# A change to a kernel

A Trainium2 kernel in raw Bass. Each change is traced through the code before it is run; then its result is given, and at the end why.

## The inputs

From the reference program:

~~~python
D_MODEL = 1024
BATCH = 1
SEQ = 256
DEPTH = 2
GRID_W = 64
CTX_LEN = 256
EPS = 1e-6
M_HEADS = 4
M_DH = D_MODEL // M_HEADS
M_WIDTH = M_HEADS * M_DH
M_CHUNK = 128
A_HEADS = 8
A_DH = D_MODEL // (2 * A_HEADS)
A_WIDTH = A_HEADS * 2 * A_DH
Q_BLOCK = 128
ROPE_BASE = 10000.0
H_WIDTH = D_MODEL
H_EMB = 33
H_FFN = 64
H_DECAY_MIN_PCT = 0.3
H_DECAY_MAX_PCT = 1.5
SHORT_CONV = 3
N_EXPERTS = 32
N_GROUPS = 4
TOPK_GROUPS = 1
TOP_K = 2
D_EXPERT = 512
MOE_BLOCK = 128
IN_SPLITS = (M_WIDTH, M_WIDTH, M_WIDTH, M_WIDTH, 4 * M_HEADS,
             A_WIDTH, A_WIDTH, A_WIDTH,
             H_WIDTH, H_WIDTH, H_WIDTH,
             3 * D_MODEL)
D_IN = sum(IN_SPLITS)
kernel_name = 'hybrid_mlstm_diffattn_hyena_moe_dit'
~~~

The reference program's inputs, by name, type and shape:

~~~text
x: float32 [1, 256, 1024]
c: float32 [1, 1024]
ctx: float32 [1, 256, 1024]
c_ctx: float32 [1024]
mod_w: float32 [2, 1024, 6144]
mod_b: float32 [2, 6144]
norm1_g: float32 [2, 1024]
norm2_g: float32 [2, 1024]
w_in: float32 [2, 1024, 13328]
merge_b: float32 [2, 3072]
m_conv_w: float32 [2, 3, 2048]
m_conv_b: float32 [2, 2048]
m_gate_b: float32 [2, 16]
m_norm_g: float32 [2, 256]
a_qnorm_g: float32 [2, 64]
a_knorm_g: float32 [2, 64]
a_lambda: float32 [2, 4, 64]
a_subln_g: float32 [2, 128]
h_conv_w: float32 [2, 3, 3072]
h_conv_b: float32 [2, 3072]
h_ffn_w1: float32 [2, 33, 64]
h_ffn_b1: float32 [2, 64]
h_ffn_w2: float32 [2, 64, 64]
h_ffn_b2: float32 [2, 64]
h_ffn_w3: float32 [2, 64, 2048]
h_freq: float32 [2, 64]
h_decay: float32 [2, 2048]
h_bias: float32 [2, 1024]
w_br_m: float32 [2, 1024, 1024]
w_br_a: float32 [2, 1024, 1024]
w_br_h: float32 [2, 1024, 1024]
w_out: float32 [2, 1024, 1024]
router_w: float32 [1024, 32]
router_b: float32 [32]
e_w1: float32 [2, 32, 1024, 512]
e_w3: float32 [2, 32, 1024, 512]
e_w2: float32 [2, 32, 512, 1024]
~~~

## The kernel

This version passes the check below. Parts that the changes do not touch are left out, as marked.

~~~python
import math
from contextlib import ExitStack, contextmanager
import numpy as np
import concourse.bass as bass
from concourse import mybir
P = 128
D = 1024
KC = D // P
SEQ = 256
NTOK = 2 * SEQ
DEPTH = 2
EPS = 1e-6
M_HEADS, M_DH = 4, 256
A_HEADS, A_DH = 8, 64
N_EXP, N_GRP, D_EXP, TOP_K = 32, 4, 512, 2
# ... lines 16 to 18 left out
SLOT = 128
# ... lines 20 to 57 left out
    def hand_over(self, sp, i, sem):
        sp.wait_ge(self.sems[i], self.counts[i])
        sp.sem_inc(sem, 16)
# ... lines 61 to 82 left out
        self.A = A
LEFT, PARITY = [], [0]
@contextmanager
def stage(nc, *names):
    PARITY[0] = 1 - PARITY[0]
    sems = [nc.alloc_semaphore(f"{name}_{PARITY[0]}") for name in names]
    yield sems
    for s in LEFT:
        nc.release_semaphore(s)
    LEFT[:] = sems
# ... lines 93 to 98 left out
def accumulate(pe, out, lhs, rhs, n):
    for k in range(n):
        last = pe.matmul(out, lhs(k), rhs(k), start=(k == 0), stop=(k == n - 1))
    return last
# ... lines 103 to 109 left out
def split_accumulate(pe, out, lhs, rhs, n, before=None):
# ... lines 111 to 116 left out
        last = pe.matmul(out, l_hi, r_lo, start=False, stop=(k == n - 1))
# ... lines 118 to 144 left out
    t0, ns = spans(l)
# ... lines 146 to 148 left out
    w_hi, w_lo = gate_weights(K, branch, s)
# ... lines 150 to 152 left out
        last = pe.matmul(out, w_hi[:, k, :], K.Hlo[:, k, t0:], start=False, stop=(k == KC - 1))
# ... lines 154 to 178 left out
    for dst, src in filter_consts(K, 0)[:4]:
        K.first.issue(sp, 9, dst, src)
    for dst, src in ((K.cols, K.A["d_cols"]), (K.modb, K.A["d_modb"])):
# ... lines 182 to 185 left out
    for dst, src in filter_consts(K, 0)[4:]:
# ... lines 187 to 193 left out
    for dst, src in constants:
        K.first.issue(sp, 6, dst, src)
def filter_consts(K, l):
    A = K.A
# ... lines 198 to 202 left out
    first = l == 0
# ... lines 204 to 210 left out
        zT, w1, w2, neg_t, w3, delta, _ = (dst for dst, _ in filter_consts(K, l))
# ... lines 212 to 225 left out
        cT, th = (K.f(kib, KC * 2).rearrange("p (k s) -> p k s", s=2) for kib in (163, 163.25))
# ... lines 227 to 229 left out
        K.mix_ahead = following = Ahead(nc, f"hyena{l}")
# ... lines 231 to 454 left out
    t0, ns = spans(l)
    nt = ns * SEQ
# ... lines 457 to 462 left out
        K.merge_ahead = ahead = Ahead(nc, f"merge{l}2")
# ... lines 464 to 480 left out
        back = K.ps[:, 6, 0:nt]
# ... lines 482 to 503 left out
            def turn(u, s):
                pe.wait_ge(z_ready, u + 1)
                pe.wait_ge(z_copied, u)
                for q in range(2 * ns):
                    last = pe.transpose(turned[:, q * P:q * P + P], z[s][:, q * P:q * P + P], K.ident)
                last.then_inc(z_turned, 1)
# ... lines 510 to 525 left out
            def step(u, s, first=False):
                project(u + 1, 1 - s, 0, None if first else u - 1)
                if not first:
                    synthesise(u - 1)
                project(u + 1, 1 - s, 1, u)
                turn(u, s)
                project(u + 1, 1 - s, 2, u)
                analyse(u)
# ... lines 534 to 581 left out
            def step(u, s, first=False, weights=True):
                if not first:
                    descale(u - 1)
                for j in range(3):
                    if j == 2:
                        copy_z(u)
                    centre(u + 1, 1 - s, j)
                    if weights:
                        weight(u + 2, s, j)
# ... lines 591 to 650 left out
            def step(u, s, first=False, weights=True):
                ch = Chain(v, chain, 3 if first else u * CHAIN + 2)
                if not first:
                    output(ch, u - 1, 1 - s)
                for j in range(3):
                    convolve(ch, u + 1, 1 - s, j)
                    if weights:
                        weight(u + 2, s, j)
                if not weights:
                    split_ahead(v, K, 2, ahead, 0)
                mix(ch, u, s)
                assert first or ch.n == CHAIN, ch.n
# ... lines 663 to 677 left out
def stage_merge(nc, K, l, branch, first):
    t0, ns = spans(l)
    nt = ns * SEQ
    order = {2: 0, 1: 1, 0: 2}[branch]
    with stage(nc, "tile_in0", "tile_in1", "cond_in", "cond_tanh", "cond_ready", "mod_in0", "mod_in1", "modulated", "mod_step", "first_rounded", "gate_split", "w_rounded", "w_split", "y_rounded", "y_split", "projected", "tanh_done", "gated",
# ... lines 683 to 688 left out
        K.mix_ahead = following = Ahead(nc, f"mix{l}{branch}")
# ... lines 690 to 694 left out
        GW = [gate_weights(K, branch, s) for s in range(2)]
# ... lines 696 to 698 left out
        th = [K.f((104 if branch else 194) + 2 * s, nt) for s in range(2)]
        bank = lambda s, j: gate_bank(branch, s) + j
# ... lines 701 to 899 left out
def stage_out(nc, K, l):
    t0, ns = spans(l)
    nt = ns * SEQ
    with stage(nc, "tile_in0", "tile_in1", "projected", "added", "squared", "summed", "w_rounded", "w_split", "y_rounded",
               "y_split") as (tile_in0, tile_in1, projected, added, squared, summed, w_rounded, w_split, y_rounded,
# ... lines 905 to 908 left out
        W = [halves(K, 168, 176, KC * 256, KC), halves(K, 88, 96, KC * 256, KC)]
# ... lines 910 to 988 left out
def stage_attention(nc, K, l):
    t0, ns = spans(l)
    nt = ns * SEQ
# ... lines 992 to 994 left out
    names = ("consts_in", "tile_in0", "tile_in1", "lam_step", "lam_sum", "q_projected", "k_projected", "v_projected",
             "squared", "v_copied", "summed", "rooted", "normed", "rotated", "roped", "scored", "maxed", "exped",
             "weighted", "turned", "copied", "mixed", "o_squared", "o_summed", "o_rooted", "unit_out", "chain", "acts",
             "q_split", "zeroed", "root_logs", "o_logs", "w_rounded", "w_split", "vt_copied", "v_turned")
    with stage(nc, *names) as (consts_in, tile_in0, tile_in1, lam_step, lam_sum, q_projected, k_projected, v_projected,
# ... lines 1000 to 1004 left out
        K.merge_ahead = ahead = Ahead(nc, f"merge{l}1")
        values_ahead = K.mix_ahead
        W = [halves(K, 160 + 8 * j, 164 + 8 * j, KC * P, KC) for j in range(3)]
# ... lines 1008 to 1089 left out
            def turn(u, n):
                pe.wait_ge(weighted, u * nq + n + 1)
                pe.wait_ge(copied, u * nq + n)
                for b in range(qtiles[n][1] // P):
                    last = pe.transpose(K.ps[:, 6, b * P:b * P + P], w[n % 2][:, b * P:b * P + P], K.ident)
                last.then_inc(turned, 1)
# ... lines 1096 to 1106 left out
            def step(u, s, first=False, more=True):
                v = (lambda *ks: project_v(u + 1, ks)) if more else (lambda *ks: None)
                q, k = (lambda *ks: project(u + 1, 0, ks, q_projected), lambda *ks: project(u + 1, 1, ks, k_projected)) if more else (
                    lambda *ks: None, lambda *ks: None)
                sums(u)
                if not first:
                    o_sums(u - 1)
                v(0, 1, 2, 3)
                rotate(u, s)
                v(4, 5, 6, 7)
                score(u, s, 0)
                pieces = [lambda: q(0, 1, 2, 3), lambda: q(4, 5, 6, 7), lambda: k(0, 1, 2, 3), lambda: k(4, 5, 6, 7)]
                for n in range(nq):
                    pieces[n]()
                    if not more and n < 2:
                        gate_products(pe, K, l, 1, ahead, 0, range(4 * n, 4 * n + 4))
                    if n == nq - 1:
                        for piece in pieces[nq:]:
                            piece()
                    else:
                        score(u, s, n + 1)
                    turn(u, n)
                    if n == 0 and more:
                        turn_v(u + 1)
                mix(u, s)
# ... lines 1132 to 1251 left out
        def _(v):
# ... lines 1253 to 1278 left out
            def unit(u, s, first=False, then=True, last=False):
# ... lines 1280 to 1286 left out
                for j in range(2):
# ... lines 1288 to 1293 left out
                    else:
                        for c in range(2):
                            part = slice(c * A_DH, c * A_DH + A_DH)
# ... lines 1297 to 1339 left out
def stage_mlstm(nc, K, l):
    t0, ns = spans(l)
    nt = ns * SEQ
# ... lines 1343 to 1348 left out
    with stage(nc, *names) as (raw_in0, raw_in1, w_rounded, w_split, qk_projected, centred, tapped, tanhed, qk_ready, v_projected,
# ... lines 1350 to 1353 left out
        raw_in = [raw_in0, raw_in1]
# ... lines 1355 to 1360 left out
        first = [t0, t0, 0, 0]
        th = K.f(194, NTOK)
        V = K.f(127, 4 * 257).rearrange("p (t d) -> p t d", t=4)
        U = [K.f(105 + 2 * i, NTOK) for i in range(2)]
        W = [K.f(109 + 8 * i, 4 * NTOK).rearrange("p (b t) -> p b t", b=4) for i in range(2)]
        den = K.f(125, 16)
        K.merge_ahead = ahead = Ahead(nc, f"merge{l}0")
        gates_ahead = K.mix_ahead
        sel = K.f(154, 8 * P).rearrange("p (r m) -> p r m", r=8)
        g, mag, low, E_all, A_all, M_all, B_all, zero_all = (K.f(109 + 2 * i, NTOK) for i in range(8))
        B, A, M, E, zero = (a[0:36, :] for a in (B_all, A_all, M_all, E_all, zero_all))
# ... lines 1372 to 1405 left out
        def _(pe):
# ... lines 1407 to 1424 left out
            def project_qk(h):
                for j in range(4):
# ... lines 1427 to 1432 left out
                    w_hi, w_lo = granule(h, j)
# ... lines 1434 to 1448 left out
            def project_o(h):
                for c in range(2):
                    w_hi, w_lo = granule(h, 6 + c)
# ... lines 1452 to 1465 left out
            def mix(h):
                for n, (t, d) in enumerate(outs):
# ... lines 1468 to 1471 left out
                    src = sources(t, d)
                    bank = K.ps[:, 4 + n % 4, 0:257]
                    accumulate(pe, bank, lambda i: W[d][:, src[i], t * P:t * P + P], lambda i: V[:, src[i], :],
                               len(src)).then_inc(summed, 1)
            def turn(h):
                pe.wait_ge(scaled, h * NT + NT)
                pe.wait_ge(tapped, min(h + 2, LAST) * 4 + 2)
                pe.wait_ge(unit_out, 2 * h)
                for c in range(2):
                    for i, t in enumerate(tiles):
                        last = pe.transpose(K.ps[:, turn_bank(h) + c, i * P:i * P + P], K.hs[:, t, h, c * P:c * P + P], K.ident)
                    last.then_inc(turned, 1)
# ... lines 1484 to 1506 left out
        def _(act):
# ... lines 1508 to 1521 left out
            def prepare(h):
                def centre(j):
# ... lines 1524 to 1527 left out
                    act.activation(qk[j][:, j % 2, first[j]:], K.ps[:, j, first[j]:], ACT.Identity,
                                   scale=K.cols[:, l, bass.ds(col, 1)],
# ... lines 1530 to 1553 left out
            def gate(h):
                for c in range(2):
                    act.wait_ge(o_projected, h * 2 + (c + 1))
                    act.activation(K.og[:, h * 2 + c, t0:], K.ps[:, o_bank(h) + c, t0:], ACT.Tanh, scale=0.5).then_inc(o_tanhed, 1)
                    weights_after(h, 5 + c)
                weights_after(h, 7)
# ... lines 1560 to 1615 left out
        def _(v):
# ... lines 1617 to 1654 left out
            def prepare(h, which):
                for j in which:
# ... lines 1657 to 1660 left out
                    src = K.ps[:, j, first[j]:].rearrange("p (s t) -> p s t", s=n)
# ... lines 1662 to 1674 left out
            def scale(h):
# ... lines 1676 to 1678 left out
            def gate(h):
                for c in range(2):
                    v.wait_ge(o_tanhed, h * 2 + (c + 1))
                    og = K.og[:, h * 2 + c, t0:]
                    v.tensor_scalar(og, og, 0.5, 0.5, ALU.mult, ALU.add).then_inc(o_ready, 1)
# ... lines 1684 to 1776 left out
def expert_tiles(K, l, e, s):
    up = lambda kib: K.f(kib, KC * D_EXP).rearrange("p (k f) -> p k f", k=KC)
    down = lambda kib: K.f(kib, 4 * D).rearrange("p (f d) -> p f d", f=4)
    places = (up(104 + 48 * s), up(120 + 48 * s), down(136 + 48 * s))
    return [(dst, K.A[w][l, bass.ds(e, 1)].rearrange("a p (k f) -> p (a k) f", k=k))
            for dst, w, k in zip(places, ("e_w1", "e_w3", "e_w2"), (KC, KC, 4))]
def stage_moe(nc, K, l):
    t0, ns = spans(l)
    nt = ns * SEQ
    T = nt // P
# ... lines 1787 to 1837 stand in the diff
            rstd = K.f(198, NTOK)[:, t0:NTOK]
            h_hi, h_lo = (K.r(kib, T * D).rearrange("p (t d) -> p t d", t=T) for kib in (152, 70))
            oh = K.r(168, T * A).rearrange("p (t n) -> p t n", t=T)
            early_turns, late_turns = [*range(T, 2 * T)][:3] + [*range(T)], [*range(T, 2 * T)][3:]
# ... lines 1842 to 1854 left out
            wsum = K.f(191.75, T)
            cnt, cum, start, nb, cumb, ovr, le = (K.f(192 + 0.125 * i, 32) for i in range(7))
            zero32 = K.f(193, 32)
            eb = K.f(193.25, 8)
# ... lines 1859 to 1867 stand in the diff
            def _(pe):
                keep_busy(pe, K, 3, 7 if ns == 2 else 4)
                pe.wait_ge(consts_in, 16)
                for k in range(KC):
                    pe.wait_ge(normed, (k + 1) * ns)
# ... lines 1873 to 1875 left out
                last.then_inc(logits, 1)
                def turn(n):
                    i, hf = n % T, n // T
                    for c in range(4):
                        k = 4 * hf + c
                        last = pe.transpose(turn_bank(n)[:, c * P:c * P + P], K.H[:, k, t0 + i * P:t0 + i * P + P], K.ident)
                    last.then_inc(h_turned, 1)
                for n in early_turns:
                    if n == 0:
                        pe.wait_ge(exped, 1)
                    turn(n)
                pe.wait_ge(routed, 1)
# ... lines 1888 to 1942 left out
            def _(v):
                ch = Chain(v, chain)
                def do(ins):
                    ch.then(ins)
                    ch.wait()
# ... lines 1948 to 1988 left out
                def rest(n):
                    v.wait_ge(h_copied, turns.index(n) + 1)
                    i, d = place(n)
                    remainder(v, h_lo[:, i, d], turn_bank(n), h_hi[:, i, d]).then_inc(h_split, 1)
                for n in range(T):
                    rest(n)
                v.wait_ge(counted, 1)
                do(v.tensor_copy(cnt, K.ps[:, 3, T * 32:T * 32 + 32]))
                do(v.tensor_tensor_scan(cum, cnt, zero32, 0.0, ALU.add, ALU.add))
                do(v.tensor_tensor(start, cum, cnt, ALU.subtract))
# ... lines 1999 to 2003 left out
                for c in range(A // 512):
                    at = slice(c * 512, c * 512 + 512)
                    for i in range(T):
                        do(v.tensor_scalar(oh[:, i, at], slot_iota[:, at], dest[:, i, 0:1], None, ALU.is_equal))
                        v.scalar_tensor_tensor(out=oh[:, i, at], in0=slot_iota[:, at], scalar=dest[:, i, 1:2], in1=oh[:, i, at].bitcast(F32),
                                               op0=ALU.is_equal, op1=ALU.add).then_inc(onehot, 1)
                    if c == 0:
# ... lines 2011 to 2028 stand in the diff
                v.tensor_scalar(eb[:, 1:2], eb[:, 1:2], float(A), None, ALU.add).then_inc(starts_ready, 1)
                do(v.tensor_copy(ints[:, START:START + 32], start[0:1, :]))
                do(v.tensor_copy(ints[:, OVER_N:OVER_N + 1], cumb[0:1, N_EXP - 1:N_EXP]))
                v.wait_ge(starts_turned, 1)
                do(v.tensor_copy(ints[:, OVER_E:OVER_E + 16], K.ps[0:1, 0, P:P + 16]))
                do(v.tensor_copy(ints[:, OVER_S:OVER_S + 16], K.ps[0:1, 0, 2 * P:2 * P + 16]))
                v.wait_ge(onehot, T * A // 512)
        with nc.Block() as block:
            number = lambda eng: eng.value_load(ints[0:1, OVER_N:OVER_N + 1], min_val=0, max_val=n_over)
            @block.sync
            def _(sp):
                n = number(sp)
                with sp.Fori(0, n_over) as b:
                    with sp.If(n > b):
                        e = sp.value_load(ints[0:1, bass.ds(b + OVER_E, 1)], min_val=0, max_val=N_EXP - 1)
                        for (dst, src), used, landed in zip(expert_tiles(K, l, e, 1), (o_half, o_up, o_down), (o_in1, o_in3, o_in2)):
                            sp.wait_ge(used, b)
                            sp.dma_start(dst, src).then_inc(landed, 16)
            @block.vector
            def _(v):
                n = number(v)
                with v.Fori(0, n_over) as b:
# ... lines 2051 to 2064 stand in the diff
                with pe.Fori(0, n_over) as b:
# ... lines 2066 to 2265 stand in the diff
            rows = K.f(48, 4 * nt).rearrange("p (r t) -> p r t", r=4)
            diag = K.f(56, 4 * nt).rearrange("p (r t n) -> p r t n", r=4, t=T)
            slot_of, w_first, w_second, w_slot = (K.f(64 + 0.25 * n, SC) for n in range(4))
            junk = [K.f(66 - 10 * n, nt) for n in range(2)]
            banks = 6
            @block.sync
            def _(sp):
                if l + 1 < DEPTH:
                    for dst, src in filter_consts(K, l + 1):
                        K.early.issue(sp, 3, dst, src)
            @block.vector
            def _(v):
                for c in range(SC):
                    v.tensor_scalar(slot_of[:, c:c + 1], K.pidx, float(c * P), None, ALU.add).then_inc(slots_ready, 1)
                for r, cols in enumerate((dest[:, :, 0:1], dest[:, :, 1:2], wsel[:, :, 0:1], wsel[:, :, 1:2])):
                    v.tensor_tensor(diag[:, r], K.ident.rearrange("p (a n) -> p a n", a=1).to_broadcast([P, T, P]), cols.to_broadcast([P, T, P]),
                                    ALU.mult).then_inc(diags, 1)
                v.wait_ge(slots_ready, SC)
                v.wait_ge(rows_copied, 4)
                def weigh(c):
                    v.wait_ge(w_ready, c)
                    for j, w in enumerate((w_first, w_second)):
                        v.scalar_tensor_tensor(out=junk[j], in0=rows[:, j, :], scalar=slot_of[:, c:c + 1], in1=rows[:, 2 + j, :], op0=ALU.is_equal,
                                               op1=ALU.mult, accum_out=w[:, c:c + 1]).then_inc(combine_step, 1)
                    v.wait_ge(combine_step, 3 * c + 2)
# ... lines 2291 to 2312 left out
            def _(pe):
# ... lines 2314 to 2316 left out
                def turn(c):
                    for hf in range(2):
                        n = 2 * c + hf
                        if n >= 2:
                            pe.wait_ge(y_split, n - 1)
                        for k in range(4):
                            last = pe.transpose(K.ps[:, n % 2, k * P:k * P + P], ys[:, 4 * hf + k, c * P:c * P + P], K.ident)
                        last.then_inc(y_turned, 1)
# ... lines 2325 to 2344 left out
            def _(act):
# ... lines 2346 to 2348 left out
                for n in range(2 * SC):
                    act.wait_ge(y_turned, n + 1)
                    act.wait_ge(w_ready, n // 2 + 1)
                    act.activation(y_hi[:, n // 2, n % 2 * 512:n % 2 * 512 + 512], K.ps[:, n % 2, :], ACT.Copy,
                                   scale=w_slot[:, n // 2:n // 2 + 1]).then_inc(y_rounded, 1)
# ... lines 2354 to 2360 left out
def build(nc, A):
    K = Core(A)
    LEFT.clear()
    with ExitStack() as ctx:
        sb = lambda n, s, d=F32: ctx.enter_context(nc.sbuf_tensor(n, s, d))
        arena_at = -(-nc.sbuf_base // 32) * 32
        low, high = sb("low_arena", [P, CUT * 256]), sb("high_arena", [P, (200 - CUT) * 256])
# ... lines 2368 to 2376 left out
        K.f, K.r = place, rounded_at
        K.i = lambda kib, n: place(kib, n).bitcast(I32)
        K.ring = lambda s, n=3072: place(64 + 12 * s, n)
        chunked = lambda kib: K.f(kib, KC * NTOK).rearrange("p (k t) -> p k t", k=KC)
        K.X, K.H, K.Y, K.YB = chunked(0), chunked(16), chunked(32), chunked(48)
        K.dft = K.f(172, 4 * 2 * SEQ).rearrange("p (c t n) -> p c t n", c=4, t=2)
        K.spec = K.f(180, 2 * 2 * D).rearrange("p (c f n) -> p c f n", c=2, f=2)
        K.neg_m = K.f(132, 8 * NTOK).rearrange("p (r t) -> p r t", r=8)
        K.gate_cols = K.f(148, 2 * 4 * 36).rearrange("p (j t r) -> p j t r", j=2, t=4)
        K.masks = K.f(150, 2 * 2 * SEQ).rearrange("p (d b t) -> p d b t", d=2, b=2)
        K.hs = K.f(154, 4 * D).rearrange("p (t h c) -> p t h c", t=4, h=M_HEADS)
        K.og = K.YB
        K.Hhi, K.Hlo = (K.r(kib, KC * NTOK).rearrange("p (k t) -> p k t", k=KC) for kib in (16, 88))
        ident = sb("ident", [P, P]); K.ident = ident[:, :]
# ... lines 2391 to 2393 left out
        before = sb("before", [P, P]); K.before = before[:, :]
# ... lines 2395 to 2402 left out
        pidx = sb("pidx", [P, 1]); K.pidx = pidx[:, :]
        route = sb("route", [P, 16]); K.route = route[:, :]
        ints = sb("ints", [1, 96], I32); K.ints = ints[:, :]
        lam4 = sb("lam4", [A_DH, DEPTH * 4]); K.lam4 = lam4[:, :].rearrange("p (l n) -> p l n", l=DEPTH)
        ps = ctx.enter_context(nc.psum_tensor("ps", [P, 8, 512], F32))
        K.ps = ps[:, :, :]
        K.early = Early(nc, 4)
        K.first = Transfers(nc, "first_in", 10)
# ... lines 2411 to 2463 left out
    A = {"d_" + k: v for k, v in tables().items()}
# ... lines 2465 to 2490 left out
        for row, src in ((0, 0), (32, 8), (64, 4), (96, 12)):
# ... lines 2492 to 2519 left out
        A[name] = g[name].reshape(DEPTH, N_EXP, chunks, P, -1).transpose(0, 1, 3, 2, 4).reshape(DEPTH, N_EXP, P, -1)
# ... lines 2521 to 2534 left out
~~~

## The check

Each version is built for the chip and then run in the instruction-level simulator with its race detector on. The run must end, and the outputs must be finite and agree with the reference within bounds. A version can fail by a data race, a semaphore race, a deadlock, NaN or inf, wrong values, a read of memory that it has not written, or a refusal by the build. The simulator fills memory that was never written with NaN and refuses most reads of bytes that still belong to an earlier tile.

## Change 1, to the kernel above

~~~diff
--- before.py
+++ after.py
@@ -1787,51 +1787,66 @@
     A = TOP_K * nt
     SC = A // P
     S = SLOT // 2
-    SO = SLOT
+    HF = D_EXP // 2
     n_over = (A - 1) // (S + 1)
-    names = ("rooted", "scaled", "normed", "h_split", "slots_ready", "rows_made", "rows_copied", "diags", "w_ready", "pt_ready", "y_rounded", "y_split", "consts_in", "w2_in0", "w2_in1", "logits", "exped", "routed", "counted", "h_turned",
+    names = ("rooted", "scaled", "normed", "h_split", "slots_ready", "rows_made", "rows_copied", "diags", "w_ready", "pt_ready", "y_rounded", "y_split", "consts_in", "logits", "exped", "routed", "counted", "h_turned",
              "h_copied", "onehot", "gathered", "sorted_", "starts_turned", "starts_ready",
-             "o_in1", "o_in3", "o_in2", "o_half", "o_taken", "o_up", "o_tanh", "o_gated", "o_down", "o_out", "o_chain",
-             "raw_in0", "raw_in1", "raw_in2", "raw_in3", "w_rounded", "w_split", "w_used", "x_rounded", "x_split",
-             "tanh_done", "gate_step", "gated", "g_turned", "g_copied", "down_done", "stored", "half_copied", "summed",
-             "padded",
+             "o_in1", "o_in3", "o_in2", "o_taken", "o_half", "o_up", "o_tanh", "o_step", "o_gated", "o_turned", "o_copied", "o_down", "o_out", "o_back", "o_stored",
+             "quarter_in0", "quarter_in1", "quarter_in2", "quarter_in3", "quarter_in4", "quarter_in5", "quarter_in6", "quarter_in7", "w2_in0", "w2_in1",
+             "taken", "half_up", "up", "tanh_done", "gate_step", "gated", "g_turned", "g_copied", "down_done", "y_out", "y_back", "stored",
              "y_turned", "combined", "added", "combine_step", "chain")
-    with stage(nc, *names) as (rooted, scaled, normed, h_split, slots_ready, rows_made, rows_copied, diags, w_ready, pt_ready, y_rounded, y_split, consts_in, w2_in0, w2_in1, logits, exped, routed, counted, h_turned,
+    with stage(nc, *names) as (rooted, scaled, normed, h_split, slots_ready, rows_made, rows_copied, diags, w_ready, pt_ready, y_rounded, y_split, consts_in, logits, exped, routed, counted, h_turned,
                                h_copied, onehot, gathered, sorted_, starts_turned, starts_ready,
-                               o_in1, o_in3, o_in2, o_half, o_taken, o_up, o_tanh, o_gated, o_down, o_out, o_chain,
-                               raw_in0, raw_in1, raw_in2, raw_in3, w_rounded, w_split, w_used, x_rounded, x_split,
-                               tanh_done, gate_step, gated, g_turned, g_copied, down_done, stored, half_copied, summed,
-                               padded, y_turned, combined, added, combine_step, chain):
-        raw_in, w2_in = [raw_in0, raw_in1, raw_in2, raw_in3], [w2_in0, w2_in1]
+                               o_in1, o_in3, o_in2, o_taken, o_half, o_up, o_tanh, o_step, o_gated, o_turned, o_copied, o_down, o_out, o_back, o_stored,
+                               quarter_in0, quarter_in1, quarter_in2, quarter_in3, quarter_in4, quarter_in5, quarter_in6, quarter_in7, w2_in0, w2_in1,
+                               taken, half_up, up, tanh_done, gate_step, gated, g_turned, g_copied, down_done, y_out, y_back, stored,
+                               y_turned, combined, added, combine_step, chain):
+        quarter_in = [[quarter_in0, quarter_in1, quarter_in2, quarter_in3], [quarter_in4, quarter_in5, quarter_in6, quarter_in7]]
+        w2_in = [w2_in0, w2_in1]
         w1, w3, w2 = ([expert_tiles(K, l, 0, s)[i][0] for s in range(2)] for i in range(3))
-        xg = [K.f(16 + 4 * s, KC * SO).rearrange("p (k t) -> p k t", k=KC) for s in range(2)]
-        gg = [K.f(24 + 2 * s, 4 * SO) for s in range(2)]
-        th = [K.f(28 + 2 * s, 4 * SO) for s in range(2)]
+        xg = [K.f(16 + 2 * s, KC * S).rearrange("p (k t) -> p k t", k=KC) for s in range(2)]
+        th = [K.f(20 + s, HF) for s in range(2)]
+        part, g = K.f(22, HF), K.f(23, HF)
+        gT = [K.f(24 + s, HF).rearrange("p (j h t) -> p j h t", j=2, h=2) for s in range(2)]
+        y = [K.f(26 + 2 * s, D // 2) for s in range(2)]
         xs = K.f(32, KC * (A + SLOT)).rearrange("p (k t) -> p k t", k=KC)
         ys = K.f(68, KC * (A + SLOT)).rearrange("p (k t) -> p k t", k=KC)
         dest = K.route[:, 0:2 * T].rearrange("p (t j) -> p t j", j=2)
         wsel = K.route[:, 8:8 + 2 * T].rearrange("p (t j) -> p t j", j=2)
         ints = K.ints
         START, OVER_E, OVER_S, OVER_N = 0, 32, 48, 64
-        def load_quarter(sp, e, p):
+        def load_quarter(sp, e, s, p):
             k = 4 * (p % 2)
             src = K.A[("e_w1", "e_w3")[p // 2]][l, bass.ds(e, 1)].rearrange("a p (k f) -> p (a k) f", k=KC)
-            sp.dma_start((w1, w3)[p // 2][0][:, k:k + 4, :], src[:, k:k + 4, :]).then_inc(raw_in[p], 16)
+            sp.dma_start((w1, w3)[p // 2][s][:, k:k + 4, :], src[:, k:k + 4, :]).then_inc(quarter_in[s][p], 16)
         def load_down(sp, e, s):
             sp.dma_start(*expert_tiles(K, l, e, s)[2]).then_inc(w2_in[s], 16)
-        def up_products(pe, s, bank, i):
+        def raise_half(pe, s, i, ks):
             w = (w1, w3)[i][s]
+            for k in ks:
+                for h in range(2):
+                    last = pe.matmul(K.ps[h * S:h * S + S, 4 * s + i, 0:HF], xg[s][:, k, :], w[:, k, h * HF:h * HF + HF],
+                                     start=(k == 0), stop=(k == KC - 1))
+            return last
+        def turn_gated(pe, s):
+            for j in range(2):
+                last = pe.transpose(K.ps[:, 4 * s, HF + j * P:HF + j * P + P], g[:, j * P:j * P + P], K.ident)
+            return last
+        def gated_turned(s):
+            return K.ps[:, 4 * s, HF:2 * HF].rearrange("p (j h t) -> p j h t", j=2, h=2)
+        def lower(pe, s):
             for f in range(4):
-                last = accumulate(pe, K.ps[:, bank + i, f * SO:f * SO + SO], lambda k: w[:, k, f * P:f * P + P], lambda k: xg[s][:, k, :], KC)
+                for h in range(2):
+                    last = pe.matmul(K.ps[h * S:h * S + S, 4 * s + 2, :], gT[s][:, f % 2, f // 2, :], w2[s][:, f, h * 512:h * 512 + 512],
+                                     start=(f == 0), stop=(f == 3))
             return last
-        def down_products(pe, s, bank):
-            g = gg[s].rearrange("p (f t) -> p f t", f=4)
-            for d in range(KC):
-                last = accumulate(pe, K.ps[:, bank + d // 4, d % 4 * SO:d % 4 * SO + SO], lambda f: w2[s][:, f, d * P:d * P + P],
-                                  lambda f: g[:, f, :], 4)
+        def turn_back(pe, s):
+            for m in range(4):
+                last = pe.transpose(K.ps[:, 4 * s + 3, m * P:m * P + P], y[s][:, m * P:m * P + P], K.ident)
             return last
-        def outputs_of(bank):
-            return K.ps[:, bank:bank + 2, 0:4 * SO].rearrange("p b (k t) -> p b k t", k=4)
+        def keep(v, s, r):
+            return v.tensor_copy(ys[:, :, bass.ds(r, S)].rearrange("p (h m) t -> p m h t", h=2),
+                                 K.ps[:, 4 * s + 3, :].rearrange("p (m h t) -> p m h t", m=4, h=2))
         with nc.Block() as block:
             sb3 = lambda kib, n=32: K.f(kib, T * n).rearrange("p (t e) -> p t e", e=n)
             total = K.ps[:, 4, t0:NTOK]
@@ -1859,9 +1874,9 @@
             @block.sync
             def _(sp):
                 K.early.hand_over(sp, 3, consts_in)
-                K.early.hand_over(sp, 0, raw_in0)
+                K.early.hand_over(sp, 0, quarter_in[0][0])
                 for p in range(1, 4):
-                    sp.sem_inc(raw_in[p], 16)
+                    sp.sem_inc(quarter_in[0][p], 16)
                 K.early.hand_over(sp, 1, w2_in0)
                 clear_left(sp)
             @block.tensor
@@ -2011,18 +2026,18 @@
                         for n in range(T, 2 * T):
                             rest(n)
                 do(v.tensor_scalar(nb, cnt, float(S), None, ALU.is_gt))
-                for j in range(1, -(-(nt - S) // SO)):
-                    do(v.scalar_tensor_tensor(out=nb, in0=cnt, scalar=float(S + SO * j), in1=nb, op0=ALU.is_gt, op1=ALU.add))
+                for j in range(1, -(-(nt - S) // S)):
+                    do(v.scalar_tensor_tensor(out=nb, in0=cnt, scalar=float(S + S * j), in1=nb, op0=ALU.is_gt, op1=ALU.add))
                 do(v.tensor_tensor_scan(cumb, nb, zero32, 0.0, ALU.add, ALU.add))
                 do(v.tensor_tensor(ovr, cumb, nb, ALU.subtract))
-                do(v.scalar_tensor_tensor(out=ovr, in0=ovr, scalar=-float(SO), in1=start, op0=ALU.mult, op1=ALU.add))
+                do(v.scalar_tensor_tensor(out=ovr, in0=ovr, scalar=-float(S), in1=start, op0=ALU.mult, op1=ALU.add))
                 do(v.tensor_scalar(le, cumb, K.pidx, None, ALU.is_le))
                 do(v.tensor_reduce(eb[:, 0:1], le, AX.X, ALU.add))
                 do(v.tensor_scalar(eb[:, 0:1], eb[:, 0:1], float(N_EXP - 1), None, ALU.min))
                 do(v.tensor_scalar(le, K.iota, eb[:, 0:1], None, ALU.is_equal))
                 do(v.tensor_tensor(le, le, ovr, ALU.mult))
                 do(v.tensor_reduce(eb[:, 1:2], le, AX.X, ALU.add))
-                do(v.tensor_scalar(eb[:, 2:3], K.pidx, float(SO), float(S - A), ALU.mult, ALU.add))
+                do(v.tensor_scalar(eb[:, 2:3], K.pidx, float(S), float(S - A), ALU.mult, ALU.add))
                 do(v.tensor_tensor(eb[:, 1:2], eb[:, 1:2], eb[:, 2:3], ALU.add))
                 do(v.tensor_tensor(eb[:, 3:4], cumb[:, N_EXP - 1:N_EXP], K.pidx, ALU.is_gt))
                 do(v.tensor_tensor(eb[:, 1:2], eb[:, 1:2], eb[:, 3:4], ALU.mult))
@@ -2051,14 +2066,19 @@
                     with v.If(n > b):
                         r = v.value_load(ints[0:1, bass.ds(b + OVER_S, 1)], min_val=0, max_val=A)
                         v.wait_ge(o_up, b)
-                        v.tensor_copy(xg[1], xs[:, :, bass.ds(r, SO)]).then_inc(o_taken, 1)
+                        v.tensor_copy(xg[1], xs[:, :, bass.ds(r, S)]).then_inc(o_taken, 1)
                         v.wait_ge(o_tanh, b + 1)
-                        v.scalar_tensor_tensor(out=th[1], in0=th[1], scalar=1.0, in1=K.ps[:, 2, 0:4 * SO], op0=ALU.add,
-                                               op1=ALU.mult).then_inc(o_chain, 1)
-                        v.wait_ge(o_chain, b + 1)
-                        v.wait_ge(o_down, b)
-                        v.scalar_tensor_tensor(out=gg[1], in0=th[1], scalar=0.5, in1=K.ps[:, 3, 0:4 * SO], op0=ALU.mult,
+                        v.wait_ge(o_gated, b)
+                        v.scalar_tensor_tensor(out=part, in0=th[1], scalar=1.0, in1=K.ps[:, 4, 0:HF], op0=ALU.add,
+                                               op1=ALU.mult).then_inc(o_step, 1)
+                        v.wait_ge(o_step, b + 1)
+                        v.wait_ge(o_up, b + 1)
+                        v.wait_ge(o_turned, b)
+                        v.scalar_tensor_tensor(out=g, in0=part, scalar=0.5, in1=K.ps[:, 5, 0:HF], op0=ALU.mult,
                                                op1=ALU.mult).then_inc(o_gated, 1)
+                        v.wait_ge(o_back, b + 1)
+                        v.wait_ge(o_stored, b)
+                        keep(v, 1, r).then_inc(o_stored, 1)
             @block.tensor
             def _(pe):
                 n = number(pe)
@@ -2066,200 +2086,146 @@
                     with pe.If(n > b):
                         pe.wait_ge(o_in1, b * 16 + 16)
                         pe.wait_ge(o_taken, b + 1)
-                        up_products(pe, 1, 2, 0).then_inc(o_half, 1)
+                        raise_half(pe, 1, 0, range(KC)).then_inc(o_half, 1)
                         pe.wait_ge(o_in3, b * 16 + 16)
-                        up_products(pe, 1, 2, 1).then_inc(o_up, 1)
+                        raise_half(pe, 1, 1, range(KC)).then_inc(o_up, 1)
                         pe.wait_ge(o_gated, b + 1)
+                        turn_gated(pe, 1).then_inc(o_turned, 1)
+                        pe.wait_ge(o_copied, b + 1)
                         pe.wait_ge(o_in2, b * 16 + 16)
-                        pe.wait_ge(o_out, b)
-                        down_products(pe, 1, 6).then_inc(o_down, 1)
+                        lower(pe, 1).then_inc(o_down, 1)
+                        pe.wait_ge(o_out, b + 1)
+                        pe.wait_ge(o_stored, b)
+                        turn_back(pe, 1).then_inc(o_back, 1)
             @block.scalar
             def _(act):
+                act.preload_act_table(ACT.Exp)
                 n = number(act)
                 with act.Fori(0, n_over) as b:
                     with act.If(n > b):
-                        r = act.value_load(ints[0:1, bass.ds(b + OVER_S, 1)], min_val=0, max_val=A)
-                        act.wait_ge(o_up, b + 1)
-                        act.wait_ge(o_gated, b)
-                        act.activation(th[1], K.ps[:, 2, 0:4 * SO], ACT.Tanh, scale=0.5).then_inc(o_tanh, 1)
+                        act.wait_ge(o_half, b + 1)
+                        act.wait_ge(o_step, b)
+                        act.activation(th[1], K.ps[:, 4, 0:HF], ACT.Tanh, scale=0.5).then_inc(o_tanh, 1)
+                        act.wait_ge(o_turned, b + 1)
+                        act.wait_ge(o_down, b)
+                        act.activation(gT[1], gated_turned(1), ACT.Copy).then_inc(o_copied, 1)
                         act.wait_ge(o_down, b + 1)
-                        act.activation(ys[:, :, bass.ds(r, SO)].rearrange("p (b k) t -> p b k t", b=2), outputs_of(6), ACT.Copy).then_inc(o_out, 1)
+                        act.wait_ge(o_back, b)
+                        act.activation(y[1], K.ps[:, 6, :], ACT.Copy).then_inc(o_out, 1)
         with nc.Block() as block:
-            GR = KC
-            EARLY = 4
-            pair_of = lambda i: (w1, w3)[i // 4][0][:, 2 * (i % 4):2 * (i % 4) + 2, :]
-            part = lambda kib: K.r(kib, 2 * D_EXP).rearrange("p (k f) -> p k f", k=2)
-            homes = [152 + 8 * q for q in range(4)] + ([52, 60, 88, 96] if ns == 1 else [])
-            NB = len(homes)
-            PRE = range(EARLY // 2) if ns == 2 else range(EARLY)
-            MID, POST = (range(2, 4), range(0)) if ns == 2 else (range(EARLY, EARLY + 1), range(EARLY + 1, GR))
-            OWN = range(NB, GR)
-            w_hi, w_lo = [part(kib) for kib in homes], [part(kib + 4) for kib in homes]
-            x2 = K.r(16, KC * 2 * S).rearrange("p (k h t) -> p k h t", k=KC, h=2)
-            u_all = K.f(20, 2 * D_EXP).rearrange("p (i f) -> p i f", i=2)
-            u, g = u_all[0:S], u_all[:, 0, :]
-            low = K.f(24, 2 * D_EXP)[0:S, :].rearrange("p (i f) -> p i f", i=2)
-            tanh = K.f(28, D_EXP)[0:S, :]
-            gT = K.f(30, 4 * SLOT).rearrange("p (f t) -> p f t", f=4)
             @block.sync
             def _(sp):
-                def quarter(e, p):
-                    sp.wait_ge(w_split, e * GR + (2 * p + 2 - GR))
-                    load_quarter(sp, e, p)
-                def body(e, s, first=False, last=False):
-                    quarter(e + 1, 2)
-                    quarter(e + 1, 3)
-                    if not last:
-                        quarter(e + 2, 0)
-                        quarter(e + 2, 1)
-                    if not first:
-                        sp.wait_ge(down_done, e)
-                    load_down(sp, e + 1, 1 - s)
-                quarter(1, 0)
-                quarter(1, 1)
-                body(0, 0, first=True)
-                with sp.Fori(0, N_EXP // 2 - 2) as i:
-                    for s in range(1, 3):
-                        body(i * 2 + s, s % 2)
-                body(N_EXP - 3, 1)
-                body(N_EXP - 2, 0, last=True)
+                def body(e, s):
+                    sp.wait_ge(half_up, e + 1)
+                    for p in range(2):
+                        load_quarter(sp, e + 2, s, p)
+                    sp.wait_ge(up, e + 1)
+                    for p in range(2, 4):
+                        load_quarter(sp, e + 2, s, p)
+                    sp.wait_ge(down_done, e + 1)
+                    load_down(sp, e + 2, s)
+                for p in range(4):
+                    load_quarter(sp, 1, 1, p)
+                load_down(sp, 1, 1)
+                with sp.Fori(0, N_EXP // 2 - 1) as i:
+                    for s in range(2):
+                        body(i * 2 + s, s)
             @block.tensor
             def _(pe):
-                def raise_(e, first=False):
-                    pe.wait_ge(x_split, e + 1)
+                pe.sem_inc(stored, 2)
+                def raise_(e, s, i):
+                    if i == 0:
+                        pe.wait_ge(taken, e + 1)
+                    for p in range(2):
+                        pe.wait_ge(quarter_in[s][2 * i + p], (e - s) * 8 + 16)
+                        last = raise_half(pe, s, i, range(4 * p, 4 * p + 4))
+                    last.then_inc((half_up, up)[i], 1)
+                def back(e, s):
+                    pe.wait_ge(y_out, e + 1)
+                    pe.wait_ge(stored, e + 1)
+                    turn_back(pe, s).then_inc(y_back, 1)
+                def step(e, s, first=False, more=True):
+                    if more:
+                        raise_(e + 1, 1 - s, 0)
+                    pe.wait_ge(gated, e + 1)
+                    turn_gated(pe, s).then_inc(g_turned, 1)
                     if not first:
-                        pe.wait_ge(summed, e)
-                    for i in range(GR):
-                        pe.wait_ge(w_split, e * GR + (i + 1))
-                        for j in range(2):
-                            k = 2 * (i % 4) + j
-                            out = K.ps[:, i // 4, :]
-                            x = x2[:, k].rearrange("p h t -> p (h t)")
-                            pe.matmul(out, x, w_hi[i % NB][:, j, :], start=(k == 0), stop=False)
-                            last = pe.matmul(out, x, w_lo[i % NB][:, j, :], start=False, stop=(k == KC - 1))
-                        last.then_inc(w_used, 1)
-                def turn(e):
-                    pe.wait_ge(gated, e + 1)
-                    for f in range(4):
-                        last = pe.transpose(K.ps[:, 2, f * P:f * P + P], g[:, f * P:f * P + P], K.ident)
-                    last.then_inc(g_turned, 1)
-                def lower(e, s):
+                        back(e - 1, 1 - s)
+                    if more:
+                        raise_(e + 1, 1 - s, 1)
+                    pe.wait_ge(g_copied, e + 1)
                     pe.wait_ge(w2_in[s], (e - s) * 8 + 16)
-                    pe.wait_ge(g_copied, e + 1)
-                    pe.wait_ge(stored, e)
-                    for d in range(KC):
-                        last = accumulate(pe, K.ps[:, 4 + 2 * s + d // 4, d % 4 * SLOT:d % 4 * SLOT + SLOT],
-                                          lambda f: w2[s][:, f, d * P:d * P + P], lambda f: gT[:, f, :], 4)
-                    last.then_inc(down_done, 1)
-                pe.wait_ge(padded, 2)
-                raise_(0, first=True)
-                turn(0)
+                    lower(pe, s).then_inc(down_done, 1)
+                raise_(0, 0, 0)
+                raise_(0, 0, 1)
+                step(0, 0, first=True)
                 with pe.Fori(0, N_EXP // 2 - 1) as i:
-                    for s in range(2):
-                        raise_(i * 2 + (s + 1))
-                        lower(i * 2 + s, s)
-                        turn(i * 2 + (s + 1))
-                raise_(N_EXP - 1)
-                lower(N_EXP - 2, 0)
-                turn(N_EXP - 1)
-                lower(N_EXP - 1, 1)
+                    for s in range(1, 3):
+                        step(i * 2 + s, s % 2)
+                step(N_EXP - 1, 1, more=False)
+                back(N_EXP - 1, 1)
             @block.scalar
             def _(act):
-                act.preload_act_table(ACT.Exp)
-                def round_(e, i, free=True):
-                    if i % 2 == 0:
-                        act.wait_ge(raw_in[i // 2], e * 16 + 16)
-                    if free:
-                        act.wait_ge(w_used, e * GR + (i + 1 - NB))
-                    act.activation(w_hi[i % NB], pair_of(i), ACT.Copy).then_inc(w_rounded, 1)
-                def take(e):
-                    r = act.value_load(ints[0:1, bass.ds(e + START, 1)], min_val=0, max_val=A)
-                    act.activation(x2[:, :, 0, :], xs[:, :, bass.ds(r, S)], ACT.Copy).then_inc(x_rounded, 1)
-                def step(e, s, first=False, more=True):
-                    for i in OWN:
-                        round_(e, i)
+                if ns == 1:
+                    act.preload_act_table(ACT.Exp)
+                def gate(e, s):
+                    act.wait_ge(half_up, e + 1)
+                    act.activation(th[s], K.ps[:, 4 * s, 0:HF], ACT.Tanh, scale=0.5).then_inc(tanh_done, 1)
+                def step(e, s, more=True):
                     if more:
-                        for i in PRE:
-                            round_(e + 1, i)
-                    act.wait_ge(w_used, e * GR + GR)
-                    if not first:
-                        act.wait_ge(gated, e)
-                    act.activation(low, K.ps[S:2 * S, 0:2, :], ACT.Copy).then_inc(half_copied, 1)
-                    if more:
-                        take(e + 1)
-                    act.wait_ge(summed, e + 1)
-                    act.activation(tanh, u[:, 0, :], ACT.Tanh, scale=0.5).then_inc(tanh_done, 1)
-                    if ns == 2 and more:
-                        for i in MID:
-                            round_(e + 1, i)
-                    if not first:
-                        store(e - 1, 1 - s)
-                    if ns == 1 and more:
-                        for i in MID:
-                            round_(e + 1, i)
+                        gate(e + 1, 1 - s)
                     act.wait_ge(g_turned, e + 1)
-                    act.activation(gT[:, :, 0:S], K.ps[:, 2, :].rearrange("p (f t) -> p f t", f=4)[:, :, 0:S], ACT.Copy).then_inc(g_copied, 1)
-                    if more:
-                        for i in POST:
-                            round_(e + 1, i)
-                def store(e, s):
-                    r = act.value_load(ints[0:1, bass.ds(e + START, 1)], min_val=0, max_val=A)
+                    act.activation(gT[s], gated_turned(s), ACT.Copy).then_inc(g_copied, 1)
                     act.wait_ge(down_done, e + 1)
-                    act.activation(ys[:, :, bass.ds(r, S)].rearrange("p (b k) t -> p b k t", b=2),
-                                   K.ps[:, 4 + 2 * s:6 + 2 * s, :].rearrange("p b (k t) -> p b k t", k=4)[:, :, :, 0:S],
-                                   ACT.Copy).then_inc(stored, 1)
-                take(0)
-                for i in range(NB):
-                    round_(0, i, free=False)
-                step(0, 0, first=True)
+                    act.activation(y[s], K.ps[:, 4 * s + 2, :], ACT.Copy).then_inc(y_out, 1)
+                gate(0, 0)
+                step(0, 0)
                 with act.Fori(0, N_EXP // 2 - 1) as i:
                     for s in range(1, 3):
                         step(i * 2 + s, s % 2)
                 step(N_EXP - 1, 1, more=False)
-                store(N_EXP - 1, 1)
-                act.wait_ge(stored, N_EXP)
             @block.vector
             def _(v):
-                def rest(e, i):
-                    v.wait_ge(w_rounded, e * GR + (i + 1))
-                    v.tensor_tensor(w_lo[i % NB], pair_of(i), w_hi[i % NB].bitcast(F32), ALU.subtract).then_inc(w_split, 1)
-                def take(e):
+                def take(e, s):
                     r = v.value_load(ints[0:1, bass.ds(e + START, 1)], min_val=0, max_val=A)
-                    v.wait_ge(x_rounded, e + 1)
-                    v.tensor_tensor(x2[:, :, 1, :], xs[:, :, bass.ds(r, S)], x2[:, :, 0, :].bitcast(F32), ALU.subtract).then_inc(x_split, 1)
-                def step(e, s, first=False, more=True):
-                    for i in OWN:
-                        rest(e, i)
-                    if more:
-                        for i in PRE:
-                            rest(e + 1, i)
+                    v.tensor_copy(xg[s], xs[:, :, bass.ds(r, S)]).then_inc(taken, 1)
+                def half(e, s, first=False):
+                    v.wait_ge(tanh_done, e + 1)
                     if not first:
-                        v.wait_ge(g_turned, e)
-                    v.wait_ge(half_copied, e + 1)
-                    v.tensor_tensor(u, K.ps[0:S, 0:2, :], low, ALU.add).then_inc(summed, 1)
-                    if more:
-                        take(e + 1)
-                    v.wait_ge(tanh_done, e + 1)
-                    v.wait_ge(summed, e + 1)
-                    v.scalar_tensor_tensor(out=tanh, in0=tanh, scalar=1.0, in1=u[:, 0, :], op0=ALU.add,
+                        v.wait_ge(gated, e)
+                    v.scalar_tensor_tensor(out=part, in0=th[s], scalar=1.0, in1=K.ps[:, 4 * s, 0:HF], op0=ALU.add,
                                            op1=ALU.mult).then_inc(gate_step, 1)
+                def gate(e, s):
+                    v.wait_ge(up, e + 1)
                     v.wait_ge(gate_step, e + 1)
-                    v.scalar_tensor_tensor(out=u[:, 0, :], in0=tanh, scalar=0.5, in1=u[:, 1, :], op0=ALU.mult,
+                    v.scalar_tensor_tensor(out=g, in0=part, scalar=0.5, in1=K.ps[:, 4 * s + 1, 0:HF], op0=ALU.mult,
                                            op1=ALU.mult).then_inc(gated, 1)
-                    if more:
-                        for i in (*MID, *POST):
-                            rest(e + 1, i)
-                v.memset(gT, 0.0).then_inc(padded, 1)
-                v.memset(u_all, 0.0).then_inc(padded, 1)
-                v.wait_ge(padded, 2)
-                take(0)
-                for i in range(NB):
-                    rest(0, i)
+                def store(e, s):
+                    r = v.value_load(ints[0:1, bass.ds(e + START, 1)], min_val=0, max_val=A)
+                    v.wait_ge(y_back, e + 1)
+                    v.wait_ge(stored, e + 2)
+                    keep(v, s, r).then_inc(stored, 1)
+                def step(e, s, first=False, then=True):
+                    half(e + 1, 1 - s)
+                    if not first:
+                        store(e - 1, 1 - s)
+                    if then:
+                        take(e + 2, s)
+                    v.wait_ge(g_turned, e + 1)
+                    gate(e + 1, 1 - s)
+                take(0, 0)
+                take(1, 1)
+                half(0, 0, first=True)
+                gate(0, 0)
                 step(0, 0, first=True)
-                with v.Fori(0, N_EXP // 2 - 1) as i:
+                with v.Fori(0, N_EXP // 2 - 2) as i:
                     for s in range(1, 3):
                         step(i * 2 + s, s % 2)
-                step(N_EXP - 1, 1, more=False)
+                step(N_EXP - 3, 1)
+                step(N_EXP - 2, 0, then=False)
+                store(N_EXP - 2, 0)
+                store(N_EXP - 1, 1)
+                v.wait_ge(stored, N_EXP + 2)
         with nc.Block() as block:
             y_hi, y_lo = (K.r(kib, SC * D).rearrange("p (c d) -> p c d", c=SC) for kib in (104, 136))
             pt = K.r(32, SC * nt).rearrange("p (c t) -> p c t", c=SC)
~~~

### Trace

**Step 1. The diff in order.**
- Constants: `SO` goes and `HF = 256` comes. The semaphore names change (raw/w/x/padded out; quarter, `taken`, `half_up`, `up`, `y_out`, `y_back` and more `o_` names in).
- SBUF tiles at 16 to 30 KiB: `xg`, `th`, `part`, `g`, `gT`, `y`.
- Helpers: tokens become the stationary operand. Set s uses PSUM banks 4s to 4s+3.
- First block: hand-over now goes to `quarter_in[0]`. Overflow batches shrink from 128 to 64.
- Overflow block: new chain on set 1 (banks 4 to 7).
- Main block: rewritten for all four engines, with weight sets 0 and 1 double buffered.

**Step 2. Space and names.** `xg` takes 8·64·4 = 2 KiB each at 16 and 18. `th` is at 20 and 21, `part` at 22, `g` at 23, `gT` at 24 and 25 (1 KiB each), `y` at 26 and 28 (2 KiB each), ending at 30. `xs` starts at 32 and, with A = 1024, holds 8·1152·4 = 36 KiB, up to 68; `ys` runs to 104. Expert tiles occupy 104 to 152 and 152 to 200. Nothing overlaps. The names tuple and the `with` tuple agree item by item: 66 entries against 61 before. `stage` keeps the previous stage's set too, which stays below the 256 on the core, of which some are reserved, unless unseen allocations are large.

`g`, `part` and `y` are now bound at function level and read late by closures. A rebinding in lines 1842 to 1854 would matter; those lines are left out, and none printed rebinds these names before use.

**Step 3. Are 15 overflow batches still enough?** A count c needs ceil(c/64) − 1 batches, so n batches need at least 64n + 1 rows. Sixteen batches over k experts need 1024 + k rows, more than A = 1024. So 15 is the maximum, and `(A - 1) // (S + 1)` = 1023//65 = 15. For A = 512, eight need 512 + k, so 7 = 511//65. The `nb` loop runs j = 1..6 for nt = 512, with last threshold 448; a count of 512 gives 7 batches, which is right. The offset `start - S*ovr + S*b + S` follows from `float(S - A)` and the later `+A`.

Spill: a batch writes at most 63 rows past its expert. Those rows are either the first 64 of a later expert, rewritten by the main loop, or come before that expert's overflow rows. Main writes of expert e end at start+64, before the overflow rows of any later expert. The order keeps `ys` right.

**Step 4. Layouts.** `raise_half` writes `K.ps[h*S:h*S+S, 4*s+i, 0:HF]`: stationary [128,64], moving [128,256], output at partition 0 or 64. Row h·64+t, column c is feature 256h+c. `turn_gated` puts feature 256h+128j+p at partition p, column 128j+64h+t, matching `"p (j h t)"`. `lower` takes `gT[s][:, f % 2, f // 2, :]`, that is f = 2h+j: right. Its output row is h·64+t with d = 512h+col. `turn_back` chunk m yields d = 512h+128m+p, so k = 4h+m. `keep` uses `"p (h m) t -> p m h t"`, the same index. All 128 rows of `g` are written, so dropping the `padded` memsets leaves nothing unwritten.

Do the interleaved groups clear each other's bits? The h = 0 and h = 1 outputs lie in quadrants 0–1 and 2–3, and the Trainium skill's PSUM page makes zero regions per bank × quadrant, so the two `start` flags are independent. The transposes share bank 4s with the i = 0 group, but only after that group is finished and read. N = 512 fp32 fills exactly one bank.

**Step 5. Overflow trips b = 0, 1.** At b = 0: `o_taken` 1, `o_half` 1, ACT tanh, `o_step` 1, `o_up` 1, `o_gated` 1, turn, `o_copied` 1, `lower`, `o_out` 1, back, `keep`. No wait points forward. At b = 1 the raise into bank 4 comes after PE has passed `o_gated` 1 (the DVE's reads) and `o_copied` 1 (ACT's reads). Bank 6 is free through `o_out` 1; bank 7 through `o_stored` 1. `g` waits `o_turned`, `gT` `o_down`, `y` `o_back`, `th` `o_step`. Every reuse is covered.

**Step 6. Main, weights.** `hand_over(sp, 0, quarter_in[0][0])` and the three `sem_inc` give 16 each; PE waits p = 0 first. PE waits `(e - s) * 8 + 16`: e = 0 gives 16, e = 1 (s = 1) 16, e = 2 32, e = 31 256. SP bodies run e = 0..29 and load through expert 31. A set is reloaded after `half_up`, `up` or `down_done` at e+1. Each load of a semaphore follows the PE wait for its previous value, so two never mix.

**Step 7. Main, order of waits.** PE raises 0, then in `step(0)` raises half of 1 (`taken` 2, issued at once by the DVE), waits `gated` 1, turns, finishes raising 1, waits `g_copied` 1, lowers. ACT meanwhile runs gate 0, gate 1 (`half_up` 2), copy, `y`. DVE runs half 0, gate 0, half 1, take 2, waits `g_turned` 1, gate 1 (`up` 2). In `step(1)` PE needs `taken` 3, given before; `back(0)` needs `y_out` 1, given. The DVE's `store(0)` needs `y_back` 1, which PE issues before raising 2's second half, while gate 2 comes after that store. No circle.

Ends: DVE loop covers 1..28, then 29, 30, stores 30 and 31. PE covers 1..30, then 31 and `back(31)`, which needs `stored` 32 = 2 + 30, meaning store 29 is done; `step(30)` does that. The final wait is 34 = 2 + 32.

**Step 8. Is `stored` a semaphore race with two incrementers?** `pe.sem_inc(stored, 2)` precedes PE's own waits and every `y_back`; `store(0)` waits `y_back` 1 and `stored` 2. The values therefore rise in one order.

**Step 9. Bank collisions and buffer reuse, middle e.** Bank 4s: tanh, then half (after `tanh_done`), then turn (after `gated`), then copy (after `g_turned`), then raise e+2, after PE's `g_copied` e+1. Bank 4s+1: raise e+2 follows `gated` e+2, later than gate e. Bank 4s+2: lower e+2 follows `back(e)`, which waited `y_out` e+1. Bank 4s+3: `stored >= e+1` means store e−2 is done.

`xg[s]`: `take(e+2)` follows gate e's `up` e+1. `th[s]`: gate e+2 waits `half_up` e+3, which PE raises after `gated` e+1. `y[s]`: written after `down_done` e+3, later in PE order than `back(e)`; the tensor engine page says matmuls complete in program order. `part` and `g` have explicit waits.

**Step 10. Operands.** Each `scalar_tensor_tensor` has at most one PSUM input; `g` and `part` are SBUF fp32. Transposes are fp32 to fp32. Column start 64 is among the allowed positions. Nothing is refused on printed rules.

**Step 11. Weighing.** No fault was met. The riskiest new access is the fp32 transpose into the upper half of bank 4s, beside columns read by ACT and the DVE; `pe.wait_ge(gated, e + 1)` closes it. Unseen rebindings of the short names remain a small risk. The forecast is a pass.

Verdict before the run: it passes the check (chance of passing: 79 in 100).

### Result

The version passed the check. It also gave the right result on a Trainium2 chip.

## Why change 1 passed

A near version failed with a data race:

~~~text
RaceCondition: Single-core race (core 0)
WRITE(low_arena) without proper synchronization with prior op READ(low_arena) which is DVE instruction #1145, but this WRITE is only synchronized with DVE instructions through #1144.
Prior Instruction I-9252 : DVE TensorScalarPtr wait:S[gate_step_1]>=1 out=[dt.float32@low_arena_set+5888:[[26624, 128], [1, 256]]] in=[dt.float32@low_arena_set+5632:[[26624, 128], [1, 256]], 0.5, dt.float32@ps_set+512:[[4096, 128], [1, 256]]] op0=AluOpType.mult reverse0=False op1=AluOpType.mult reverse1=False apply_transpose=False is_tensor_scalar_addr=False is_scalar_tensor_tensor=True is_tensor_tensor_scan=False negate_second_output=False  update:S[gated_1]++1
[cut]
~~~

From that version to this one:

~~~diff
--- before.py
+++ after.py
@@ -2069,4 +2069,5 @@
                         v.tensor_copy(xg[1], xs[:, :, bass.ds(r, S)]).then_inc(o_taken, 1)
                         v.wait_ge(o_tanh, b + 1)
+                        v.wait_ge(o_gated, b)
                         v.scalar_tensor_tensor(out=part, in0=th[1], scalar=1.0, in1=K.ps[:, 4, 0:HF], op0=ALU.add,
                                                op1=ALU.mult).then_inc(o_step, 1)
@@ -2077,4 +2078,5 @@
                                                op1=ALU.mult).then_inc(o_gated, 1)
                         v.wait_ge(o_back, b + 1)
+                        v.wait_ge(o_stored, b)
                         keep(v, 1, r).then_inc(o_stored, 1)
             @block.tensor
@@ -2188,6 +2190,8 @@
                     r = v.value_load(ints[0:1, bass.ds(e + START, 1)], min_val=0, max_val=A)
                     v.tensor_copy(xg[s], xs[:, :, bass.ds(r, S)]).then_inc(taken, 1)
-                def half(e, s):
+                def half(e, s, first=False):
                     v.wait_ge(tanh_done, e + 1)
+                    if not first:
+                        v.wait_ge(gated, e)
                     v.scalar_tensor_tensor(out=part, in0=th[s], scalar=1.0, in1=K.ps[:, 4 * s, 0:HF], op0=ALU.add,
                                            op1=ALU.mult).then_inc(gate_step, 1)
@@ -2200,4 +2204,5 @@
                     r = v.value_load(ints[0:1, bass.ds(e + START, 1)], min_val=0, max_val=A)
                     v.wait_ge(y_back, e + 1)
+                    v.wait_ge(stored, e + 2)
                     keep(v, s, r).then_inc(stored, 1)
                 def step(e, s, first=False, then=True):
@@ -2211,5 +2216,5 @@
                 take(0, 0)
                 take(1, 1)
-                half(0, 0)
+                half(0, 0, first=True)
                 gate(0, 0)
                 step(0, 0, first=True)
~~~

`part` at 22 KiB is one buffer for both sets, so every `half` overwrites what the previous `gate` read. The line that keeps this right is `v.wait_ge(gated, e)` in `half`, skipped only for `half(0, 0, first=True)`, which has no earlier reader in its block.

The near version lacks it. Its message names I-9252: it waits `gate_step_1` at 1, reads `low_arena` at 5632 (22·256, `part`) and `ps` at 512 (bank 1), writes 5888 (`g`) and increments `gated_1`. That is `gate(0, 0)`. The write is cut off, but the only `low_arena` input of that read is `part`, and the next instruction in the printed code that writes `part` is `half(1, 1)`.

Nothing else orders that pair. `half(1, 1)` waits `tanh_done` 2, which follows `half_up` 2, and the tensor engine raises that half before its own `pe.wait_ge(gated, e + 1)`. The rule, from the message, is that a DVE write needs synchronization with an earlier DVE read; issue order is not counted. The Trainium skill's Vector page warns similarly, for read-after-write only.

The overflow block differs: `o_tanh` b+1 follows `o_half` b+1, which the tensor engine issues after its `o_gated` b wait, so `part` was already ordered there.

The next such place is `keep`: 64-row writes to `ys` by neighbouring experts can overlap, and `v.wait_ge(stored, e + 2)` orders them.

The trace in hindsight. The forecast was right. The deciding words are in step 9, "`part` and `g` have explicit waits": true, but `v.wait_ge(gated, e)` is neither quoted nor walked, and step 5's list of reuses omits `part`. Step 3 says "The order keeps `ys` right" and step 8 treats `stored` only as a count; neither names `stored` e+2 as the line ordering overlapping `keep` writes. Step 11 ranks the transposes riskiest, while the near version broke at `part`. Recounted and right: 66 and 61 names, 15 and 7 batches, `quarter_in` up to 256, final `stored` 34. Step 2's doubt about rebinding rested on left-out lines; the pass settles it for this version.

To carry over. When a double-buffered pipeline keeps one scratch tile shared by both sets, find the wait that orders each write after the previous read on the same engine, and check whether the other waits imply it, since they did in the overflow loop but not in the main one.
